# A change to a kernel

A Trainium2 kernel in Tile for eight cores. Each change is traced through the code before it is run; then its result is given, and at the end why.

## The inputs

From the reference program:

~~~python
D_MODEL = 2048
BATCH = 1
SEQ = 256
DEPTH = 2
N_META = 16
D_MIX = 2 * D_MODEL
EPS = 1e-6
POOL_WIDTH = D_MIX // 4
POOL_WINDOWS = (2, 4, 8, 16)
POOL_GROUP = POOL_WIDTH // 4
SSD_WIDTH = D_MIX // 2
SSD_HEADDIM = 64
SSD_HEADS = SSD_WIDTH // SSD_HEADDIM
SSD_GROUPS = 4
SSD_STATE = 128
SSD_CONV = 4
SSD_CHUNK = 128
SSD_CONV_DIM = SSD_WIDTH + 2 * SSD_GROUPS * SSD_STATE
ATTN_WIDTH = D_MIX // 4
ATTN_HEADDIM = 128
ATTN_HEADS = ATTN_WIDTH // ATTN_HEADDIM
ATTN_KV_HEADS = 2
IDX_HEADS = 16
IDX_HEADDIM = 64
INDEX_TOPK = 256
Q_BLOCK = 128
ROPE_THETA = 500000.0
ROPE_FRACTION = 4
SPLIT_SIZES = (POOL_WIDTH, POOL_WIDTH,
               SSD_WIDTH, SSD_CONV_DIM, SSD_HEADS,
               ATTN_HEADS * ATTN_HEADDIM,
               ATTN_KV_HEADS * ATTN_HEADDIM,
               ATTN_KV_HEADS * ATTN_HEADDIM,
               ATTN_WIDTH,
               IDX_HEADS * IDX_HEADDIM, IDX_HEADDIM, IDX_HEADS)
D_IN = sum(SPLIT_SIZES)
def setup_float32(seed: int = 0) -> dict:
    key = jax.random.key(0)
    ks = jax.random.split(key, 14)
    f = jnp.float32
    x = jax.random.normal(ks[0], (BATCH, SEQ, D_MODEL), f)
    meta_tokens = jax.random.normal(ks[1], (N_META, D_MODEL), f)
    pre_norm_w = 1.0 + 0.1 * jax.random.normal(ks[2], (DEPTH, D_MODEL), f)
    post_norm_w = 1.0 + 0.1 * jax.random.normal(ks[3], (DEPTH, D_MODEL), f)
    w_in = jax.random.normal(ks[4], (DEPTH, D_MODEL, D_IN), f) * D_MODEL ** -0.5
    pool_w = jax.random.normal(ks[5], (DEPTH, len(POOL_WINDOWS), POOL_GROUP, POOL_GROUP), f) * POOL_GROUP ** -0.5
    pool_scale = 1.0 + 0.1 * jax.random.normal(ks[6], (DEPTH, POOL_WIDTH), f)
    conv_w = jax.random.normal(ks[7], (DEPTH, SSD_CONV, SSD_CONV_DIM), f) * SSD_CONV ** -0.5
    conv_b = 0.01 * jax.random.normal(ks[8], (DEPTH, SSD_CONV_DIM), f)
    dt0 = jnp.exp(jax.random.uniform(ks[9], (DEPTH, SSD_HEADS), f)
                  * (math.log(0.1) - math.log(0.001)) + math.log(0.001))
    dt_bias = dt0 + jnp.log(-jnp.expm1(-dt0))
    a_log = jnp.log(jax.random.uniform(ks[10], (DEPTH, SSD_HEADS), f, minval=1.0, maxval=16.0))
    d_skip = 1.0 + 0.1 * jax.random.normal(ks[11], (DEPTH, SSD_HEADS), f)
    ssd_norm_w = 1.0 + 0.1 * jax.random.normal(ks[12], (DEPTH, SSD_WIDTH), f)
    w_out = jax.random.normal(ks[13], (DEPTH, D_MIX, D_MODEL), f) * D_MIX ** -0.5
    return {'x': x, 'meta_tokens': meta_tokens, 'pre_norm_w': pre_norm_w, 'post_norm_w': post_norm_w,
            'w_in': w_in, 'pool_w': pool_w, 'pool_scale': pool_scale, 'conv_w': conv_w, 'conv_b': conv_b,
            'dt_bias': dt_bias, 'a_log': a_log, 'd_skip': d_skip, 'ssd_norm_w': ssd_norm_w, 'w_out': w_out}
def setup_float32(seed=0):
    import zlib
    import numpy as np
    out = dict(_drawn_inputs(seed))
    spreads = {}
    factors = {'conv_b': 4.119}
    for name, (base, spread) in spreads.items():
        noise = np.random.default_rng([zlib.crc32(name.encode()), seed]).standard_normal(out[name].shape)
        drawn = base * np.exp(spread * noise) if base else spread * noise
        out[name] = __import__('jax').numpy.asarray(drawn.astype(out[name].dtype))
    for name, factor in factors.items():
        out[name] = (out[name] * factor).astype(out[name].dtype)
    return out
def setup_inputs():
    return {k: jnp.asarray(v).astype(jnp.bfloat16) for k, v in setup_float32(0).items()}
~~~

## The kernel

This version passes the check below. Parts that the changes do not touch are left out, as marked.

~~~python
import math
import numpy as np
import ml_dtypes
from concourse import mybir, bass
BF = mybir.dt.bfloat16
F32 = mybir.dt.float32
AF = mybir.ActivationFunctionType
OP = mybir.AluOpType
AX = mybir.AxisListType
G8 = [list(range(8))]
T = 272
TT = [(0, 128), (128, 128), (256, 16)]
D = 2048
NK = 16
# ... lines 15 to 27 left out
def _consts():
# ... lines 29 to 31 left out
    pq = np.zeros((128, 128), np.float32)
# ... lines 33 to 57 left out
    def rope(rot, d, reps):
        half = rot // 2
        inv = np.power(np.float32(500000.0), -(np.arange(half, dtype=np.float32) * 2.0 / rot)).astype(np.float32)
        ang = t.astype(np.float32)[None, :] * inv[:, None]
        c = np.ones((d, T), np.float32)
        s = np.zeros((d, T), np.float32)
        c[:half] = np.cos(ang)
        c[half:rot] = np.cos(ang)
        s[:half] = np.sin(ang)
        s[half:rot] = np.sin(ang)
        return np.tile(c, (reps, 1)), np.tile(s, (reps, 1))
# ... lines 69 to 90 left out
def kernel(tc, ins, outs):
    nc = tc.nc
    out = outs[0]
    w_in, w_out = ins["w_in"], ins["w_out"]
# ... lines 95 to 106 left out
    with es:
# ... lines 108 to 113 left out
        psT = es.enter_context(tc.psum_pool(name="psT", bufs=1))
        def ps_mm(shape, dt=F32, name="pmm"):
            return psA.tile(shape, dt, name=name, tag="mm")
        def ps_ix(shape, dt=F32, name="pix"):
            return psI.tile(shape, dt, name=name, tag="ix")
        def ps_cv(shape, dt=F32, name="pcv"):
            return psC.tile(shape, dt, name=name, tag="cv")
        def ps_at(shape, dt=F32, name="pat"):
            return psT.tile(shape, dt, name=name, tag="at")
        act_last = [None]
        def aord(i):
            if act_last[0] is not None:
                tc.add_manual_dep(i.ins, act_last[0].ins.name,
                                  mybir.DependencyInfo(mybir.DependencyClass.NoSync, mybir.DependencyReason.DATA), reason="actset")
# ... lines 128 to 134 left out
        def wdma(out_, in_, depth=3):
            i = nc.sync.dma_start(out=out_, in_=in_)
            if len(paced) >= depth:
                tc.add_manual_dep(i.ins, paced[-depth].ins.name,
                                  mybir.DependencyInfo(mybir.DependencyClass.Sync, mybir.DependencyReason.DATA), reason="pace")
            paced.append(i)
# ... lines 141 to 147 left out
        nc.sync.dma_start(out=xt[0][16:128, H0], in_=ins["x"][0, 0:112, H0])
        nc.scalar.dma_start(out=xt[1][:, H0], in_=ins["x"][0, 112:240, H0])
        nc.sync.dma_start(out=idt[:], in_=id_d[:, :])
        nc.scalar.dma_start(out=pw0[:], in_=ins["pre_norm_w"][0].rearrange("(m p) -> m p", p=128))
        nc.sync.dma_start(out=xt[0][0:16, :], in_=ins["meta_tokens"][:, :])
        nc.scalar.dma_start(out=xt[2][0:16, :], in_=ins["x"][0, 240:256, :])
        nc.sync.dma_start(out=xt[0][16:128, H1], in_=ins["x"][0, 0:112, H1])
        nc.scalar.dma_start(out=xt[1][:, H1], in_=ins["x"][0, 112:240, H1])
# ... lines 156 to 159 left out
        def C(n, w=None):
            o, k = off[n]
            return cb[:, o:o + (w or k)]
        ident, ones, identf = idt[:], C("ones"), idtf[:]
# ... lines 164 to 169 left out
        WIN = [w_in[l].rearrange("(k p) n -> p k n", p=128) for l in range(2)]
        W = [{}, {}]
        def load_w(l, name, segs, width, pieces=2):
            t = wpool.tile([128, NK, width], BF, name=f"w{l}_{name}", tag=f"w_{name}")
            W[l][name] = t
            kk = NK // pieces
# ... lines 176 to 182 stand in the diff
        kvh = sp // 4
        def load_small(l):
            t = wpool.tile([128, NK, 128], BF, name=f"w{l}_small", tag="w_small")
            W[l]["small"] = t
# ... lines 187 to 193 stand in the diff
            pr = cpool.tile([50, 128], BF, name=f"p{l}_rows")
            d = P[l]
            d["rows"] = pr
            gpar, ggrp = gp % 2, gp // 2
            ab = cpool.tile([128, 12], BF, name=f"p{l}_ab")
            for i, nm in enumerate(("a_log", "dt_bias", "d_skip")):
                q.dma_start(out=ab[:, 4 * i:4 * i + 4], in_=ins[nm][l:l + 1, bass.ds(gp * 4, 4)].broadcast_to([128, 4]))
            d["ab"] = ab
            q.dma_start(out=pr[0:16, :], in_=ins["pre_norm_w"][l].rearrange("(m p) -> m p", p=128))
            q.dma_start(out=pr[16:32, :], in_=ins["post_norm_w"][l].rearrange("(m p) -> m p", p=128))
            bcsrc = 2048 + gpar * 512 + ggrp * 128
            for i, src in enumerate((gp * 256, gp * 256 + 128, bcsrc)):
                q.dma_start(out=pr[32 + 4 * i:36 + 4 * i, :], in_=ins["conv_w"][l][:, bass.ds(src, 128)])
            q.dma_start(out=pr[44:46, :], in_=ins["conv_b"][l, bass.ds(gp * 256, 256)].rearrange("(m p) -> m p", p=128))
            q.dma_start(out=pr[46:47, :], in_=ins["conv_b"][l:l + 1, bass.ds(bcsrc, 128)])
            q.dma_start(out=pr[47:48, :], in_=ins["pool_scale"][l:l + 1, bass.ds(gp * 128, 128)])
# ... lines 210 to 216 stand in the diff
            for i in range(2):
                for hh in range(2):
                    nc.vector.tensor_copy(c[hh * 64:hh * 64 + 64, 50 + i:51 + i], d["ab"][hh * 64:hh * 64 + 64, 8 + 2 * i + hh:9 + 2 * i + hh])
            d["prew"], d["postw"] = c[:, 0:16], c[:, 16:32]
            d["cw"] = [[c[:, 32 + 4 * i + k:33 + 4 * i + k] for k in range(4)] + [c[:, 44 + i:45 + i]] for i in range(3)]
            nc.vector.tensor_scalar(out=c[:, 52:55], in0=c[:, 44:47], scalar1=40.0, scalar2=None, op0=OP.add)
            d["cb40"] = [c[:, 52 + i:53 + i] for i in range(3)]
            d["sc"] = [c[:, 47 + i:48 + i] for i in range(5)]
            dg = cpool.tile([128, 3, 4, 128], BF, name=f"diag{l}", tag="diag")
            for i in (0, 1, 2):
                eng = nc.vector if l == 0 and i < 2 else nc.gpsimd
                for k in range(4):
                    eng.tensor_scalar(out=dg[:, i, k, :], in0=ident, scalar1=d["cw"][i][k], scalar2=None, op0=OP.mult)
            d["diag"] = dg
        def load_rest(l, after=None):
            t = wpool.tile([128, 2, 128], BF, name=f"w{l}_pw")
            nc.sync.dma_start(out=t[:], in_=ins["pool_w"][l].rearrange("g c d -> (g c) d")[bass.ds(grp * 256, 256), bass.ds(par * 128, 128)].rearrange("(k p) d -> p k d", p=128))
            W[l]["pw"] = t
            t = wpool.tile([128, 4, D], BF, name=f"w{l}_out", tag=f"w_out{l}")
            W[l]["out"] = t
# ... lines 237 to 243 stand in the diff
        cf = cpool.tile([128, 4 * T], F32, name="cf")
        for i in range(4):
            nc.vector.memset(cf[:, i * T:(i + 1) * T], 1.0 - i % 2)
        pcb = cpool.tile([128, 3 * T + 34], BF, name="pcb")
# ... lines 248 to 251 left out
                nc.gpsimd.memset(Ut[:, k, :], 1.0)
                nc.gpsimd.affine_select(out=Ut[:, k, :], in_=Ut[:, k, :], pattern=[[1, T]], compare_op=OP.is_ge, fill=0.0,
                                        base=-128 * k, channel_multiplier=-1)
        def load_cols(l, nm):
# ... lines 256 to 262 stand in the diff
        load_small(0)
        load_cols(0, "iq")
        nc.sync.dma_start(out=cf[0:32, 0:2 * T], in_=cf_d[0:32, :])
        nc.sync.dma_start(out=cf[0:16, 2 * T:], in_=cf_d[32:48, :])
# ... lines 267 to 270 left out
        wdma(pcb[:], pcb_d[bass.ds(sp * 128, 128), :])
        wdma(pcf[:], pcf_d[bass.ds(sp * 128, 128), :])
        Cq, Sq, Ci, Si = (cf[:, i * T:(i + 1) * T] for i in range(4))
        es.enter_context(tc.manual_schedule(engines={mybir.EngineType.PE, mybir.EngineType.DVE}))
        prewf = cpool.tile([128, NK], F32, name="prewf")
        pw_w = ps_mm([128, T], name="pwarm")
        for _ in range(18):
            nc.tensor.matmul(pw_w[:], lhsT=wz[:, 0:128], rhs=wz[:], start=True, stop=True)
        ppw = ps_cv([128, 16], BF, name="ppw")
# ... lines 280 to 291 left out
        prr = ps_cv([128, T], name="prr")
        def first_rs():
            for i, (t0, n) in enumerate(TT):
                dr = xpool.tile([128, 128], F32, name=f"dr{i}")
                nc.vector.tensor_scalar(out=dr[:n, :n], in0=identf[:n, :n], scalar1=rs0[:n, i:i + 1], scalar2=None, op0=OP.mult)
                nc.tensor.matmul(prr[:, t0:t0 + n], lhsT=onesf[:n, :], rhs=dr[:n, :n], start=True, stop=True)
            nc.vector.tensor_copy(rsr[:].rearrange("p r f -> p (r f)"), prr[:])
        def first_u(m):
            pt = ps_ix([128, T], BF, name="ptx")
            for i, (t0, n) in enumerate(TT):
                nc.tensor.matmul(pt[:, t0:t0 + n], lhsT=xt[i][:, m * 128:(m + 1) * 128], rhs=ident[:, :n], is_transpose=True, start=True, stop=True)
            nc.vector.tensor_scalar(out=uT[:, m, :], in0=pt[:], scalar1=prewf[:, m:m + 1], scalar2=None, op0=OP.mult)
        def load_late():
            xo[0] = xpool.tile([128, D], BF, name="xo", tag="xt0")
            for nm in ("z", "aq", "pg", "ag"):
                load_cols(0, nm)
            nc.sync.dma_start(out=xo[0][0:34, :], in_=ins["x"][0, bass.ds(34 * (sp * 7 // 8) + 18 * ((sp + 7) // 8), 34), :])
            nc.sync.dma_start(out=xo[0][34:50, :], in_=ins["meta_tokens"][:, :])
            load_rest(0)
        def load_next():
            load_params(1)
            load_small(1)
            for nm in ("iq", "bc", "pv", "x", "aq", "z", "pg", "ag"):
                load_cols(1, nm)
        hT = cpool.tile([128, NK, 34], F32, name="hT")
        def own_residual():
            for hf in range(2):
                ph = ps_cv([128, 8, 34], name="ph")
# ... lines 320 to 326 stand in the diff
                self.n, self.side, self.every = 0, None, 2
            def gen(self):
                for nm, w, c0, evac in self.items:
                    ps = ps_mm([128, T], name="pproj")
                    for k in range(NK):
                        nc.tensor.matmul(ps[:], lhsT=W[cur[0]][w][:, k, c0:c0 + 128], rhs=urhs(k), start=k == 0, stop=k == NK - 1)
                        if k == NK - 1:
                            evac(ps)
                            self.done.add(nm)
# ... lines 336 to 357 left out
        def sigmoid(src, bias40, nm):
            sg = wk.tile([128, T], F32, name=nm, tag="sg", bufs=2)
            nc.scalar.activation(sg[:], src, AF.Relu, bias=bias40)
            nc.scalar.activation(sg[:], sg[:], AF.Exp, scale=-1.0, bias=c40[:])
            nc.scalar.activation(sg[:], sg[:], AF.Ln, bias=1.0)
            nc.scalar.activation(sg[:], sg[:], AF.Exp, scale=-1.0)
            return sg
        def warm(n):
            pw = ps_mm([128, T], name="pwarm")
            for _ in range(n):
                nc.tensor.matmul(pw[:], lhsT=ident, rhs=cb[:, 0:T], start=True, stop=True)
        def zp(shape, dt, name, z=None):
# ... lines 370 to 373 left out
        ALL = slice(None)
        smf = zp([128, 384], F32, "smf", ALL)
        ik_all = zp([128, T], BF, "ik_all", ALL)
        iw_r = zp([128, 8, 34], BF, "iw_r", ALL)
        pvb = zp([128, 384], BF, "pvb", (ALL, slice(T, 384)))
        ki2 = [zp([128, T], BF, "ki2a", slice(64, 128)), zp([128, T], BF, "ki2b", slice(0, 64))]
        dw_p = zp([128, 6, 66], BF, "dw", ALL)
        work_p = [zp([128, T], F32, f"work{i}", ALL if i else None) for i in range(2)]
        selm = zp([128, 384], BF, "selm", ALL)
        vraw = zp([128, 384], BF, "vraw", (ALL, slice(T, 384)))
        xs_p = zp([128, 2 * T + 112], BF, "xs", (ALL, slice(2 * T, 2 * T + 112)))
        M_p = [zp([128, 432], BF, f"M{h}", (ALL, slice(416, 432))) for h in range(4)]
        xdt = zp([128, 3, 4, 128], BF, "xdt", ALL)
        qT = zp([128, 384], BF, "qT", (ALL, slice(T, 384)))
        maskT = zp([128, 3, 384], BF, "maskT", (ALL, ALL, slice(T, 384)))
        Pt_p = [zp([128, T if q < 2 else 384], BF, f"Pt{q}", None if q < 2 else (ALL, slice(T, 384))) for q in range(3)]
        for l in range(2):
# ... lines 391 to 398 left out
            TAGS = {"bcy_all": "big1", "osb_t": "big1", "orvp": "kv_all", "orv1": "yg", "orv2": "bcg", "ot0": "E0", "ot1": "E1", "ot2": "E2", "ot3": "E3", "hb": "ub", "sq": "sqt", "sq2": "sqt", "ysq": "sqt", "selb": "rp1", "rsg": "srs", "tp": "tp", "hp": "kv_all2", "ssr": "work0", "ss_all": "work1"}
            def wt(shape, dt, name):
                return wk.tile(shape, dt, name=name, tag=TAGS.get(name, name))
            def rope(outap, x_, xb, perm, cc, s_, pst, eng=nc.vector):
                parts = [slice(0, 64), slice(64, 128)] if isinstance(outap, list) else [slice(0, 128)]
                outs_ = outap if isinstance(outap, list) else [outap]
                psw = pst([128, T], name="psw")
                nc.tensor.matmul(psw[:], lhsT=perm, rhs=xb, start=True, stop=True)
                t1 = wt([128, T], F32, "rp1")
                t2 = wt([128, T], F32, "rp2")
                eng.tensor_tensor(out=t1[:], in0=x_, in1=cc, op=OP.mult)
                nc.vector.tensor_tensor(out=t2[:], in0=psw[:], in1=s_, op=OP.mult)
                for o_, q_ in zip(outs_, parts):
                    i_ = eng.tensor_tensor(out=o_, in0=t1[q_], in1=t2[q_], op=OP.add)
                return i_
# ... lines 414 to 418 left out
            kv_all = wt([64, 8, T], BF, "kv_all")
# ... lines 420 to 423 left out
            hold = {}
            def ev_small(ps):
                nc.vector.tensor_tensor(out=smb[:], in0=ps[:], in1=rrow, op=OP.mult)
                with tc.collective(replica_groups=G8, shared_outs=[ik_all[0:64, :], iw_r[0:2]], sems=1, stream="a") as cc:
                    (rc,) = cc.sems
                    inc = cc.remote_dma_broadcast_einops(ik_all[0:64, :], smb[96:104, :], remote_sem=rc, repeat="R p f -> S (R p) f")
                    inc += cc.remote_dma_broadcast_einops(iw_r[0:2], smb[104:106, :].rearrange("p (s f) -> p s f", s=8), remote_sem=rc, rearrange="R p S f -> S p R f")
# ... lines 431 to 452 left out
            def ev_silu(outap, nm):
                def f(ps):
                    zr = wt([128, T], BF, nm)
                    nc.vector.tensor_tensor(out=zr[:], in0=ps[:], in1=rrow, op=OP.mult)
                    sg = sigmoid(zr[:], c40[:], "sg" + nm)
                    nc.gpsimd.tensor_tensor(out=outap, in0=zr[:], in1=sg[:], op=OP.mult)
                return f
            tiles = {"small": ("small", 0, ev_small), "iq": ("iq", 0, ev_iq), "bc": ("bc", 0, ev_x(2)), "pv": ("pv", 0, ev_pv),
                     "x0": ("x", 0, ev_x(0)), "x1": ("x", 128, ev_x(1)),
                     "z0": ("z", 0, ev_silu(zs[:, 0, :], "zr0")), "z1": ("z", 128, ev_silu(zs[:, 1, :], "zr1")), "aq": ("aq", 0, ev_aq),
                     "pg": ("pg", 0, ev_gate("pg")), "ag": ("ag", 0, ev_gate("ag"))}
# ... lines 464 to 466 left out
            order = ["small", "iq", "bc", "pv", "x0", "x1"] if l else ["x0", "x1", "small", "iq", "bc", "pv"]
            order += ["z0", "z1", "aq", "pg", "ag"]
            bg = Bg([(nm,) + tiles[nm] for nm in order])
            end = {nm: 16 * (i + 1) for i, nm in enumerate(order)}
            S, I, B, V, X0, X1, AQ = (end[nm] for nm in ("small", "iq", "bc", "pv", "x0", "x1", "aq"))
            events = []
            def on(pos):
                def deco(f):
                    events.append((pos, len(events), f))
                    return f
                return deco
            chunks = [(0, 3), (3, 3), (6, 2)]
            Es, dws, rws, Ms, Pts = [], {}, [], [], []
            n_ = {}
# ... lines 481 to 484 left out
            if l == 0:
# ... lines 486 to 490 left out
                on(28)(first_rs)
                on(28)(lambda: ev_x(0)(stash[0]))
                on(30)(lambda: prep_params(0))
            @on(S)
            def _():
                nc.gpsimd.tensor_tensor(out=crs[:], in0=Cq, in1=rrow, op=OP.mult)
                nc.gpsimd.tensor_tensor(out=srs[:], in0=Sq, in1=rrow, op=OP.mult)
            @on(S + 20)
            def _():
                pdt = ps_cv([128, 3, 4], name="pdt")
# ... lines 501 to 503 left out
                nc.vector.tensor_tensor(out=dtr[:], in0=pdt[:], in1=p["ab"][:, 4:8].unsqueeze(1).broadcast_to([128, 3, 4]), op=OP.add)
# ... lines 505 to 508 left out
                n_["dtr"], n_["dab"] = dtr, dab
                n_["Aex"] = wt([128, 4], F32, "Aex")
                aord(nc.scalar.activation(n_["Aex"][:], p["ab"][:, 0:4], AF.Exp))
            @on(S + 28)
            def _():
                dt = n_["dt"] = wt([128, 3, 4], F32, "dt")
                nc.vector.scalar_tensor_tensor(out=dt[:], in0=n_["dtr"][:], scalar=0.0, in1=n_["dab"][:], op0=OP.max, op1=OP.add)
                da = wt([128, 3, 4], F32, "da")
                nc.vector.scalar_tensor_tensor(out=da[:], in0=dt[:], scalar=-1.0, in1=n_["Aex"][:].unsqueeze(1).broadcast_to([128, 3, 4]), op0=OP.mult, op1=OP.mult)
                n_["dab16"] = wt([128, 3, 4], BF, "dab16")
                nc.vector.tensor_copy(n_["dab16"][:], da[:])
            @on(S + 34)
            def _():
                ccol = n_["ccol"] = wt([128, 3, 4], F32, "ccol")
                pcc = ps_cv([128, 3, 4], name="pcc")
                for b, (s0, sn) in enumerate(TT):
                    for i in range(b + 1):
                        nc.tensor.matmul(pcc[:sn, b, :], lhsT=U[:, i, s0:s0 + sn], rhs=n_["dab16"][:, i, :], start=i == 0, stop=i == b)
                nc.vector.tensor_copy(ccol[:, 0:2, :], pcc[:, 0:2, :])
                nc.vector.tensor_copy(ccol[:16, 2, :], pcc[:16, 2, :])
            def decay(h):
                ccol = n_["ccol"]
                pd = ps_cv([128, T], name="pd")
                for i, (t0, n) in enumerate(TT):
                    nc.tensor.matmul(pd[:, t0:], lhsT=n_["dab16"][:, i, h:h + 1].broadcast_to([128, 128]), rhs=U[:, i, t0:], start=i == 0, stop=i == 2)
                nd = wk.tile([128, 432], F32, name=f"nd{h}", tag="nd", bufs=2)
                E = wt([128, 432], BF, f"E{h}")
                for i, (t0, n) in enumerate(TT):
                    o = (0, 272, 416)[i]
                    nc.scalar.activation(nd[:n, o:o + T - t0], pd[:n, t0:], AF.Relu, scale=-1.0, bias=ccol[:n, i, h:h + 1])
                nc.scalar.activation(E[:, 0:416], nd[:, 0:416], AF.Exp, scale=-1.0)
# ... lines 540 to 546 stand in the diff
                with tc.collective(replica_groups=G8, shared_outs=[qi_r[:]], sems=1, stream="b") as cc:
                    (rc,) = cc.sems
                    inc = cc.remote_dma_broadcast_einops(qi_r[:], qi[:], remote_sem=rc, rearrange="R p S f -> S p R f")
                    cc.wait_inc(rc, inc, acquire=[qi_r[:]])
                with tc.collective(replica_groups=G8, shared_outs=[kv_all[:]], sems=1, stream="a") as cc:
                    (rc,) = cc.sems
                    inc = cc.remote_dma_broadcast_einops(kv_all[:], smb[0:64, :], remote_sem=rc, repeat="R p f -> S p R f")
                    cc.wait_inc(rc, inc, acquire=[kv_all[:]])
            @on(I + 20)
            def _():
                pk1 = ps_ix([128, T], name="pk1")
                nc.tensor.matmul(pk1[:], lhsT=C("dk"), rhs=ik_all[:], start=True, stop=True)
                ki_done = rope([ki2[0][0:64], ki2[1][64:128]], pk1[:], ik_all[:], C("pk"), Ci, Si, ps_ix)
                if l == 1:
                    load_rest(1, ki_done)
                pw_ = ps_ix([128, 3, 2], name="pw_")
                wcol = wt([128, 3, 2], F32, "wcol")
                for c, (r0, nr) in enumerate(chunks):
                    nc.tensor.matmul(pw_[:nr * 34, c, :], lhsT=iw_r[:, r0:r0 + nr, :].rearrange("p r f -> p (r f)"), rhs=ident[:, 0:2], start=True, stop=True)
                nc.vector.tensor_copy(wcol[:102, 0:2, :], pw_[:102, 0:2, :])
                nc.vector.tensor_copy(wcol[:68, 2, :], pw_[:68, 2, :])
                for h2 in range(2):
                    for c, (r0, nr) in enumerate(chunks):
                        dw = dw_p[:, 3 * h2 + c, :]
                        nc.gpsimd.tensor_scalar(out=dw[:nr * 34, 0:34], in0=C("delta")[:nr * 34, :], scalar1=wcol[:nr * 34, c, h2:h2 + 1], scalar2=None, op0=OP.mult)
                        dws[h2, c] = dw
            def conv(i, c0, c1, outap):
                @on(c0)
                def _():
                    pc = ps_cv([128, T], name="pconv")
                    for k in range(4):
                        nc.tensor.matmul(pc[:], lhsT=p["diag"][:, i, k, :], rhs=xps[i][:, k:k + T], start=k == 0, stop=k == 3)
                    n_["pc", i] = pc, sigmoid(pc[:], p["cb40"][i], f"sgc{i}")
# ... lines 580 to 586 stand in the diff
                    n_["bcy_all"] = wt([128, 2, 8, T], BF, "bcy_all")
                dst = n_["bcy_all"][:, kind]
                with tc.collective(replica_groups=G8, shared_outs=[dst], sems=1, stream="b") as cc:
                    (rc,) = cc.sems
                    inc = cc.remote_dma_broadcast_einops(dst, bcy[:, kind, :], remote_sem=rc, repeat="R p f -> S p R f")
                    cc.wait_inc(rc, inc, acquire=[dst])
            on(B + 17)(lambda: share(0))
            conv(0, X0 + (10 if l else 24), X0 + (24 if l else 38), xs[:, 0, :])
            conv(1, X1 + (10 if l else 16), X1 + (24 if l else 30), xs[:, 1, :])
            def score(h2, c, r0, nr):
                m = nr * 34
# ... lines 598 to 604 stand in the diff
                    on(I + 28 + 2 * (3 * h2 + c))(lambda a=(h2, c, r0, nr): score(*a))
            work = [w_[:34, :] for w_ in work_p]
            m8 = [wt([34, 8], F32, f"m8{i}") for i in range(2)]
            selb = wt([34, T], F32, "selb")
            def topk_steps():
# ... lines 610 to 615 left out
                nc.vector.tensor_scalar(out=selb[:], in0=work[0], scalar1=-2.0e38, scalar2=NEG, op0=OP.is_gt, op1=OP.mult)
# ... lines 617 to 619 left out
            @on(I + 42)
            def _():
                psc = ps_ix([66, T], name="psc")
                for i, (rw, m, dw) in enumerate(rws):
                    nc.tensor.matmul(psc[:], lhsT=dw[:m, :], rhs=rw[:m, :], start=i == 0, stop=i == 5)
                nc.vector.tensor_tensor(out=work[0], in0=psc[:34, :], in1=pcf[:34, :T], op=OP.add)
                bg.side = topk_steps()
                bg.every = 3 if l else 2
            @on(V + 5)
            def _():
                pvt_ps = ps_cv([128, 3, 128], BF, name="pvt_ps")
                pvt = n_["pvt"] = wt([128, 3, 128], BF, "pvt")
                for i in range(3):
                    nc.tensor.transpose(pvt_ps[:, i, :], pvb[:, i * 128:(i + 1) * 128], ident)
                nc.scalar.copy(pvt[:], pvt_ps[:])
            @on(V + 11)
            def _():
                py = ps_cv([128, T], name="py")
                for i, (t0, n) in enumerate(TT):
                    nc.tensor.matmul(py[:, t0:], lhsT=n_["pvt"][:, i, :], rhs=pcb[:, i * T + t0:(i + 1) * T], start=i == 0, stop=i == 2)
                nc.scalar.copy(bcy[:, 1, :], py[:])
                share(1)
            @on(I + 52)
# ... lines 643 to 652 stand in the diff
                pv = ps_at([128, 3, 128], BF, name="pv")
                for i in range(3):
                    nc.tensor.transpose(pv[:, i, :], vraw[:, i * 128:(i + 1) * 128], ident)
                nc.scalar.copy(vt[:], pv[:])
# ... lines 657 to 668 stand in the diff
                nc.vector.tensor_copy(bcg[:, 0], n_["bcy_all"][:, 0, bass.ds((vp // 2) * 2, 2), :])
            @on(G + 3)
            def _():
                bcg = n_["bcg"]
                Bt, Ct = bcg[:, 0, 0], bcg[:, 0, 1]
                gps = ps_cv([128, 432], name="gps")
                nc.tensor.matmul(gps[:, 0:272], lhsT=Bt[:, 0:128], rhs=Ct, start=True, stop=True)
                nc.tensor.matmul(gps[:, 272:416], lhsT=Bt[:, 128:256], rhs=Ct[:, 128:272], start=True, stop=True)
                nc.tensor.matmul(gps[:, 416:432], lhsT=bcg[:, 0].rearrange("p a t -> p (a t)")[:, 256:384], rhs=Ct[:, 256:272], start=True, stop=True)
                gmk = wt([128, 432], BF, "gmk")
                nc.vector.tensor_tensor(out=gmk[:, 0:272], in0=gps[:, 0:272], in1=Ut[:, 0, :], op=OP.mult)
                nc.vector.tensor_tensor(out=gmk[:, 272:416], in0=gps[:, 272:416], in1=Ut[:, 1, 128:272], op=OP.mult)
# ... lines 681 to 692 stand in the diff
                    for j in range(2):
                        nc.tensor.transpose(px[:, i, j * 128:(j + 1) * 128], xs_p[:, j * T + i * 128:j * T + (i + 1) * 128], ident)
                for hh in range(2):
                    nc.vector.tensor_tensor(out=xdt[:, :, hh::2, hh * 64:hh * 64 + 64], in0=px[:].rearrange("p i (h c) -> p i h c", h=4)[:, :, hh::2, :],
                                            in1=n_["dt"][:, :, hh::2].unsqueeze(3).broadcast_to([128, 3, 2, 64]), op=OP.mult)
            yg = wt([128, 2, T], F32, "yg")
            ysq = wt([128, 2, T], BF, "ysq")
            def ssd_out(i):
                pyd = ps_cv([128, T], name="pyd")
# ... lines 702 to 707 left out
                nc.vector.scalar_tensor_tensor(out=yg[:, i, :], in0=xs[:, i, :], scalar=p["sc"][3 + i], in1=pyd[:], op0=OP.mult, op1=OP.add)
            def ssd_gate(i):
                nc.vector.tensor_tensor(out=yg[:, i, :], in0=yg[:, i, :], in1=zs[:, i, :], op=OP.mult)
                nc.scalar.activation(ysq[:, i, :], yg[:, i, :], AF.Square)
            for i in range(2):
                on(Q + 3 * i)(lambda i=i: ssd_out(i))
                on(Q + 5 + 3 * i)(lambda i=i: ssd_gate(i))
            @on(Q + 14)
            def _():
                pss = ps_cv([128, T], name="pss")
                for i in range(2):
                    nc.tensor.matmul(pss[:], lhsT=ones, rhs=ysq[:, i, :], start=i == 0, stop=i == 1)
                ssr, ss_all = work_p[0][0:1, :], work_p[1][0:8, :]
                nc.vector.tensor_copy(ssr, pss[0:1, :])
                with tc.collective(replica_groups=G8, shared_outs=[ss_all], sems=1, stream="b") as cc:
# ... lines 723 to 729 stand in the diff
                pms = ps_ix([128, 3, 34], name="pms")
                for i in range(3):
                    nc.tensor.matmul(pms[:, i, :], lhsT=selm[:, i * 128:(i + 1) * 128], rhs=ident[:, :34], start=True, stop=True)
                mts = wt([128, 102], BF, "mts")
                nc.vector.tensor_copy(mts[:], pms[:].rearrange("p a b -> p (a b)"))
                mt_all = wt([128, 8, 102], BF, "mt_all")
                with tc.collective(replica_groups=G8, shared_outs=[mt_all[:]], sems=1, stream="a") as cc:
                    (rc,) = cc.sems
                    inc = cc.remote_dma_broadcast_einops(mt_all[:], mts[:], remote_sem=rc, repeat="R p f -> S p R f")
# ... lines 739 to 741 left out
            @on(AQ + 4)
            def _():
                rope(qT[:, :T], hold["aq"][:], aqb[:], C("pq"), crs[:], srs[:], ps_at)
            @on(AQ + 12)
            def _():
                for qt, (q0, qn) in enumerate(TT):
                    kend = q0 + qn
                    pl = ps_ix([128, T], name="pl")
                    nc.tensor.matmul(pl[:, :kend], lhsT=qT[:, q0:q0 + 128], rhs=n_["kT"][:, :kend], start=True, stop=False)
# ... lines 751 to 756 left out
                    nc.vector.tensor_scalar(out=st[:qn, 1:2], in0=st[:qn, 0:1], scalar1=-scale, scalar2=None, op0=OP.mult)
# ... lines 758 to 760 left out
            @on(AQ + 20)
            def _():
                for Pt, st, qn, kend in Pts:
                    nc.vector.reciprocal(st[:qn, 3:4], st[:qn, 2:3])
                    nc.vector.tensor_scalar(out=Pt[:qn, :kend], in0=Pt[:qn, :kend], scalar1=st[:qn, 3:4], scalar2=None, op0=OP.mult)
            @on(AQ + 25)
            def _():
                ptp = ps_at([128, 3, T], BF, name="ptp")
# ... lines 769 to 774 left out
            mix = wt([128, 4, T], BF, "mix")
            @on(AQ + 6)
            def _():
                nc.vector.tensor_copy(n_["bcg"][:, 1], n_["bcy_all"][:, 1, bass.ds((vp // 2) * 2, 2), :])
            @on(AQ + 18)
            def _():
                pz = n_["pz"] = ps_cv([128, T], name="pz")
                for i in range(2):
                    nc.tensor.matmul(pz[:], lhsT=Wl["pw"][:, i, :], rhs=n_["bcg"][:, 1, i], start=i == 0, stop=i == 1)
            @on(AQ + 25)
            def _():
                prs = ps_cv([128, T], name="prs")
                nc.tensor.matmul(prs[:], lhsT=pcf[:, T:T + 128], rhs=work_p[1][:], start=True, stop=True)
# ... lines 788 to 815 stand in the diff
            sq = wt([128, 4, 136], BF, "sq")
            t1 = wt([128, 16, 34], F32, "nt1")
            if l == 0:
                hp = wt([128, 16, 34], F32, "hp")
                tp = wt([128, 16, 34], F32, "tp")
            def reduce(pc):
                pr_ = ps_cv([128, 136], name="pred")
                for r in range(8):
                    nc.tensor.matmul(pr_[:], lhsT=ident, rhs=orv[pc][:, r, :], start=r == 0, stop=r == 7)
                nc.scalar.activation(sq[:, pc, :], pr_[:], AF.Square)
                nc.vector.tensor_tensor(out=t1[:, pc * 4:pc * 4 + 4, :], in0=pr_[:].rearrange("p (m f) -> p m f", m=4),
                                        in1=p["postw"][:, pc * 4:pc * 4 + 4].unsqueeze(2).broadcast_to([128, 4, 34]), op=OP.mult)
                if l == 0:
                    nc.vector.tensor_tensor(out=tp[:, pc * 4:pc * 4 + 4, :], in0=t1[:, pc * 4:pc * 4 + 4, :],
                                            in1=P[1]["prew"][:, pc * 4:pc * 4 + 4].unsqueeze(2).broadcast_to([128, 4, 34]), op=OP.mult)
            for pc in range(4):
                for m4 in range(4):
                    m = pc * 4 + m4
# ... lines 834 to 837 left out
                    for k in range(k0, 4):
                        nc.tensor.matmul(po_[:], lhsT=Wl["out"][:, k, m * 128:(m + 1) * 128], rhs=mix[:, k, :], start=k == 0, stop=k == 3)
                    dst = osb_t[:, pc, :, m4 * 34:(m4 + 1) * 34]
                    src = po_[:].rearrange("p (s f) -> p s f", s=8)
                    if m % 2:
                        nc.scalar.copy(dst, src)
                    else:
                        nc.vector.tensor_copy(dst, src)
                with tc.collective(replica_groups=G8, shared_outs=[orv[pc]], sems=1, stream="ab"[pc % 2]) as cc:
                    (rc,) = cc.sems
                    inc = cc.remote_dma_broadcast_einops(orv[pc], osb_t[:, pc], remote_sem=rc, rearrange="R p S f -> S p R f")
                    cc.wait_inc(rc, inc, acquire=[orv[pc]])
                if pc == 2:
                    reduce(0)
            if l == 0:
                nc.vector.tensor_tensor(out=hp[:], in0=hT[:], in1=P[1]["prew"].unsqueeze(2).broadcast_to([128, 16, 34]), op=OP.mult)
            ptok1 = ps_at([128, 34], name="ptok")
            def tok_mm(pt, sqt, ms):
                for m in ms:
                    nc.tensor.matmul(pt[:], lhsT=ones, rhs=sqt[:, m // 4, (m % 4) * 34:(m % 4 + 1) * 34], start=m == 0, stop=m == 15)
            def tok_rs(pt, r):
                aord(nc.scalar.activation(r, pt[:], AF.Ln, bias=epst[:], scale=1.0 / D))
# ... lines 860 to 869 left out
            def bc_(a, nm):
                return a[:].unsqueeze(1).broadcast_to([128, nm, 34])
            if l == 0:
# ... lines 873 to 876 left out
                for h in range(2):
                    nc.vector.tensor_tensor(out=tp[:, H[h], :], in0=tp[:, H[h], :], in1=bc_(r1, 8), op=OP.mult)
                for h in range(2):
                    nc.vector.tensor_tensor(out=ub[:, h], in0=tp[:, H[h], :], in1=hp[:, H[h], :], op=OP.add)
                    with tc.collective(replica_groups=G8, shared_outs=[u_all[h][:]], sems=1, stream="ab"[h]) as cc:
                        (rc,) = cc.sems
                        inc = cc.remote_dma_broadcast_einops(u_all[h][:], ub[:, h].rearrange("p m f -> p (m f)"), remote_sem=rc, repeat="R p f -> S p R f")
                        cc.wait_inc(rc, inc, acquire=[u_all[h][:]])
                warm(8)
                for h in range(2):
                    nc.vector.tensor_tensor(out=t1[:, H[h], :], in0=t1[:, H[h], :], in1=bc_(r1, 8), op=OP.mult)
                for h in range(2):
                    nc.vector.tensor_tensor(out=hT[:, H[h], :], in0=hT[:, H[h], :], in1=t1[:, H[h], :], op=OP.add)
                    aord(nc.scalar.activation(sq2[:, 2 * h:2 * h + 2, :], hT[:, H[h], :].rearrange("p (a m) f -> p a (m f)", a=2), AF.Square))
# ... lines 891 to 896 left out
                with tc.collective(replica_groups=G8, shared_outs=[rsr[:]], sems=1, stream="a") as cc:
                    (rc,) = cc.sems
                    inc = cc.remote_dma_broadcast_einops(rsr[:], r2[:], remote_sem=rc, repeat="R p f -> S p R f")
                    cc.wait_inc(rc, inc, acquire=[rsr[:]])
            else:
# ... lines 902 to 912 left out
                for a in range(4):
# ... lines 914 to 921 left out
                    with tc.collective(replica_groups=G8, shared_outs=[oq[a]], sems=1, stream="ab"[a % 2]) as cc:
                        (rc,) = cc.sems
                        inc = cc.remote_dma_broadcast_einops(oq[a], ot[:], remote_sem=rc, repeat="R p f -> S p R f")
# ... lines 925 to 928 left out
~~~

## The check

Each version is built for the chip and then run in the instruction-level simulator with its race detector on. The run must end, and the outputs must be finite and agree with the reference within bounds. A version can fail by a data race, a semaphore race, a deadlock, NaN or inf, wrong values, a read of memory that it has not written, or a refusal by the build. The simulator fills memory that was never written with NaN and refuses most reads of bytes that still belong to an earlier tile. Tile gives a tile its slot at its first write; tiles of one tag take their slots in the order in which the code first writes them, while other ready work may be reordered; a deadlock over slots is found when the kernel is built.

## Change 1, to the kernel above

~~~diff
--- before.py
+++ after.py
@@ -176,7 +176,7 @@
             for (dst, src, n) in segs:
                 for pc in range(pieces):
                     wdma(t[:, pc * kk:(pc + 1) * kk, dst:dst + n],
-                         WIN[l][:, pc * kk:(pc + 1) * kk, bass.ds(src, n)], depth=3 if l == 0 else 2)
+                         WIN[l][:, pc * kk:(pc + 1) * kk, bass.ds(src, n)], depth=2 if pieces == 4 and l == 0 else 3)
         par = sp % 2
         grp = sp // 2
         qd = sp % 4
@@ -187,7 +187,7 @@
             nc.vector.memset(t[:, :, 64:128], 0.0)
             for (dst, src, n) in ((0, 8224 + (qd // 2) * 256 + kvh * 128 + (qd % 2) * 64, 64),
                                   (64, 7168 + sp * 4, 4), (96, 10784 + sp * 8, 8), (104, 10848 + sp * 2, 2)):
-                wdma(t[:, :, dst:dst + n], WIN[l][:, :, bass.ds(src, n)], depth=8 if l == 0 else 2)
+                wdma(t[:, :, dst:dst + n], WIN[l][:, :, bass.ds(src, n)], depth=8 if l == 0 else 3)
         P = [{}, {}]
         def load_params(l):
             q = nc.gpsimd
@@ -210,7 +210,7 @@
             q.dma_start(out=pr[48:50, :], in_=ins["ssd_norm_w"][l, bass.ds(gp * 256, 256)].rearrange("(m p) -> m p", p=128))
         def prep_params(l):
             d = P[l]
-            pt = ps_cv([128, 50], BF, name="ppar")
+            pt = (ps_at if l else ps_cv)([128, 50], BF, name="ppar")
             nc.tensor.transpose(pt[:], d["rows"][:], ident[:50, :50])
             c = cpool.tile([128, 56], F32, name=f"p{l}_cols")
             nc.vector.tensor_copy(c[:, 0:50], pt[:])
@@ -237,7 +237,7 @@
             for h in range(2):
                 cs = slice(h * 1024, (h + 1) * 1024)
                 for i, r0 in enumerate((sp * 128, sp * 256 + 1024, sp * 256 + 1152, sp * 128 + 3072)):
-                    wdma(t[:, i, cs], w_out[l][bass.ds(r0, 128), cs], depth=3 if l == 0 else 2)
+                    wdma(t[:, i, cs], w_out[l][bass.ds(r0, 128), cs], depth=3)
                     if after is not None:
                         tc.add_manual_dep(paced[-1].ins, after.ins.name,
                                           mybir.DependencyInfo(mybir.DependencyClass.Sync, mybir.DependencyReason.DATA), reason="hold")
@@ -256,7 +256,7 @@
             c0, n = {"iq": (sp * 128 + 9760, 128), "bc": (par * 512 + grp * 128 + 6144, 128), "pv": (sp * 128, 128),
                      "x": (sp * 256 + 4096, 256), "aq": (sp * 128 + 7200, 128), "z": (sp * 256 + 2048, 256),
                      "pg": (sp * 128 + 1024, 128), "ag": (sp * 128 + 8736, 128)}[nm]
-            load_w(l, nm, [(0, c0, n)], n)
+            load_w(l, nm, [(0, c0, n)], n, pieces=4 if l or nm in ("aq", "pg", "ag") else 2)
         xo = [None]
         load_params(0)
         load_cols(0, "x")
@@ -320,7 +320,7 @@
                 for m8 in range(8):
                     m = hf * 8 + m8
                     nc.tensor.matmul(ph[:, m8, :], lhsT=xo[0][:50, m * 128:(m + 1) * 128], rhs=pcb[:50, 3 * T:3 * T + 34], start=True, stop=True)
-                nc.vector.tensor_copy(hT[:, hf * 8:(hf + 1) * 8, :], ph[:])
+                nc.scalar.copy(hT[:, hf * 8:(hf + 1) * 8, :], ph[:])
         class Bg:
             def __init__(self, items):
                 self.items, self.done, self.g = list(items), set(), self.gen()
@@ -540,7 +540,7 @@
                 nc.scalar.activation(E[:16, 416:432], nd[:16, 416:432], AF.Exp, scale=-1.0)
                 Es.append(E)
             for h in range(4):
-                on((S + 36 + 4 * h) if h < 2 else I + 36 + 4 * h)(lambda h=h: decay(h))
+                on((S + 36 + 4 * h) if h < 2 and l else I + 43 + 3 * h)(lambda h=h: decay(h))
             @on(I + 6)
             def _():
                 rope(qi[:].rearrange("p s f -> p (s f)"), hold["iq"][:], iqb[:], C("pi"), Ci, Si, ps_ix)
@@ -580,7 +580,7 @@
                 @on(c1)
                 def _():
                     pc, sg = n_["pc", i]
-                    nc.vector.scalar_tensor_tensor(out=outap, in0=pc[:], scalar=p["cw"][i][4], in1=sg[:], op0=OP.add, op1=OP.mult)
+                    n_["silu", i] = nc.vector.scalar_tensor_tensor(out=outap, in0=pc[:], scalar=p["cw"][i][4], in1=sg[:], op0=OP.add, op1=OP.mult)
             conv(2, B + 6, B + 17, bcy[:, 0, :])
             def share(kind):
                 if kind == 0:
@@ -598,7 +598,10 @@
                 pr = ps_ix([128, T], name="pr")
                 nc.tensor.matmul(pr[:m, :], lhsT=qi_r[:, r0:r0 + nr, :].rearrange("p r f -> p (r f)"), rhs=ki2[h2][:], start=True, stop=True)
                 rw = wt([128, T], BF, f"rw{h2}{c}")
-                nc.vector.tensor_scalar(out=rw[:m, :], in0=pr[:m, :], scalar1=0.0, scalar2=None, op0=OP.max)
+                if c == 1:
+                    nc.scalar.activation(rw[:m, :], pr[:m, :], AF.Relu)
+                else:
+                    nc.vector.tensor_scalar(out=rw[:m, :], in0=pr[:m, :], scalar1=0.0, scalar2=None, op0=OP.max)
                 rws.append((rw, m, dws[h2, c]))
             for h2 in range(2):
                 for c, (r0, nr) in enumerate(chunks):
@@ -643,10 +646,10 @@
             def _():
                 kraw = n_["kraw"] = wt([128, T], BF, "kraw")
                 kv4 = (gp // 4) * 4
-                nc.gpsimd.tensor_copy(kraw[0:64, :], kv_all[:, bass.ds(kv4, 1), :].rearrange("p a t -> p (a t)"))
-                nc.gpsimd.tensor_copy(kraw[64:128, :], kv_all[:, bass.ds(kv4 + 1, 1), :].rearrange("p a t -> p (a t)"))
-                nc.gpsimd.tensor_copy(vraw[0:64, :T], kv_all[:, bass.ds(kv4 + 2, 1), :].rearrange("p a t -> p (a t)"))
-                nc.gpsimd.tensor_copy(vraw[64:128, :T], kv_all[:, bass.ds(kv4 + 3, 1), :].rearrange("p a t -> p (a t)"))
+                for dst, slot in ((kraw[0:64, :], 0), (kraw[64:128, :], 1), (vraw[0:64, :T], 2), (vraw[64:128, :T], 3)):
+                    i_ = nc.gpsimd.tensor_copy(dst, kv_all[:, bass.ds(kv4 + slot, 1), :].rearrange("p a t -> p (a t)"))
+                    tc.add_manual_dep(i_.ins, n_["silu", 2].ins.name,
+                                      mybir.DependencyInfo(mybir.DependencyClass.Sync, mybir.DependencyReason.DATA), reason="order")
             @on(I + 64)
             def _():
                 vt = n_["vt"] = wt([128, 3, 128], BF, "vt")
@@ -657,12 +660,11 @@
             @on(I + 64)
             def _():
                 n_["kT"] = wt([128, T], BF, "kT")
-                rope(n_["kT"][:], n_["kraw"][:], n_["kraw"][:], C("pq"), Cq, Sq, ps_at, nc.gpsimd)
+                rope(n_["kT"][:], n_["kraw"][:], n_["kraw"][:], C("pq"), Cq, Sq, ps_ix, nc.gpsimd)
             if l == 0:
                 on(I)(load_next)
-                on(AQ + 24)(lambda: prep_params(1))
-                on(AQ + 16)(own_residual)
-            G = B + 40
+                on(AQ + 1)(own_residual)
+            G = B + (42 if l == 0 else 44)
             @on(G)
             def _():
                 bcg = n_["bcg"] = wt([128, 2, 2, T], BF, "bcg")
@@ -681,12 +683,12 @@
                 nc.vector.tensor_tensor(out=gmk[:16, 416:432], in0=gps[:16, 416:432], in1=Ut[:16, 2, 256:272], op=OP.mult)
                 for h in range(4):
                     M = M_p[h]
-                    eng = nc.vector if h < 3 else nc.gpsimd
+                    eng = nc.vector if h < 2 else nc.gpsimd
                     eng.tensor_tensor(out=M[:, 0:416], in0=Es[h][:, 0:416], in1=gmk[:, 0:416], op=OP.mult)
                     eng.tensor_tensor(out=M[:16, 416:432], in0=Es[h][:16, 416:432], in1=gmk[:16, 416:432], op=OP.mult)
                     Ms.append(M)
-            Q = max(G + 20, X1 + 36)
-            @on(max(Q - 8, X1 + 28))
+            Q = max(G + 20, X1 + 40)
+            @on(Q - 8)
             def _():
                 px = ps_cv([128, 3, 256], BF, name="px")
                 for i in range(3):
@@ -723,7 +725,7 @@
                     (rc,) = cc.sems
                     inc = cc.remote_dma_broadcast_einops(ss_all, ssr, remote_sem=rc, repeat="R p f -> S (R p) f")
                     cc.wait_inc(rc, inc, acquire=[ss_all])
-            K = I + 42 + (54 if l else 34)
+            K = I + 42 + (58 if l else 34)
             @on(K)
             def _():
                 bg.flush()
@@ -788,28 +790,34 @@
                 rsg = wt([128, T], F32, "rsg")
                 aord(nc.scalar.activation(rsg[:], prs[:], AF.Ln, bias=epst[:], scale=1.0 / 512))
                 aord(nc.scalar.activation(rsg[:], rsg[:], AF.Exp, scale=-0.5))
-                zp = wt([128, T], BF, "pgs")
-                nc.vector.scalar_tensor_tensor(out=zp[:], in0=n_["pz"][:], scalar=p["sc"][0], in1=hold["pg"][:], op0=OP.mult, op1=OP.mult)
-                nc.vector.tensor_tensor(out=mix[:, 0, :], in0=zp[:], in1=hold["pgs"][:], op=OP.mult)
-                for i in range(2):
-                    nc.vector.scalar_tensor_tensor(out=mix[:, 1 + i, :], in0=yg[:, i, :], scalar=p["sc"][1 + i], in1=rsg[:], op0=OP.mult, op1=OP.mult)
+                n_["rsg"] = rsg
             for pos, _i, f in sorted(events, key=lambda e: e[:2]):
                 bg.to(pos)
                 f()
             bg.to(176)
+            rsg = n_["rsg"]
+            zp = wt([128, T], BF, "pgs")
+            nc.vector.scalar_tensor_tensor(out=zp[:], in0=n_["pz"][:], scalar=p["sc"][0], in1=hold["pg"][:], op0=OP.mult, op1=OP.mult)
+            nc.vector.tensor_tensor(out=mix[:, 0, :], in0=zp[:], in1=hold["pgs"][:], op=OP.mult)
+            for i in range(2):
+                nc.vector.scalar_tensor_tensor(out=mix[:, 1 + i, :], in0=yg[:, i, :], scalar=p["sc"][1 + i], in1=rsg[:], op0=OP.mult, op1=OP.mult)
             po_at = ps_at([128, T], name="po")
             for kt, (k0, kn) in enumerate(TT):
                 nc.tensor.matmul(po_at[:, k0:], lhsT=n_["vt"][:, kt, :], rhs=PT[:, kt, k0:], start=kt == 0, stop=kt == 2)
             def obank(m):
-                return (ps_mm if m % 5 in (0, 2) else ps_ix)([128, T], name="pout")
+                if m in (5, 6):
+                    return ps_cv([128, T], name="pout")
+                return (ps_mm if (m if m < 5 else m - 7) % 5 in (0, 2) else ps_ix)([128, T], name="pout")
             pre = {}
-            for m in range(5):
+            for m in range(7):
                 pre[m] = obank(m)
                 for k in range(3):
                     nc.tensor.matmul(pre[m][:], lhsT=Wl["out"][:, k, m * 128:(m + 1) * 128], rhs=mix[:, k, :], start=k == 0, stop=False)
             zo = wt([128, T], BF, "ags")
             nc.vector.tensor_tensor(out=zo[:], in0=po_at[:], in1=hold["ag"][:], op=OP.mult)
             nc.vector.tensor_tensor(out=mix[:, 3, :], in0=zo[:], in1=hold["ags"][:], op=OP.mult)
+            if l == 0:
+                prep_params(1)
             osb_t = wt([128, 4, 8, 136], BF, "osb_t")
             orvp = wt([128, 2, 8, 136], BF, "orvp")
             orv = [orvp[:, 0], wt([128, 8, 136], BF, "orv1")[:], wt([128, 8, 136], BF, "orv2")[:], orvp[:, 1]]
~~~

### Trace

1. Hunks in order.
- `load_w`: pace depth becomes 2 for four-piece layer-0 loads, else 3. `load_small` and `load_rest`: depth 2 becomes 3 for layer 1.
- `prep_params`: layer 1's `ppar` moves from tag "cv" to "at".
- `load_cols`: four pieces for layer 1 and for aq, pg, ag.
- `own_residual`: the `hT` copy moves from VectorE to ScalarE, and its event from AQ+16 to AQ+1.
- `decay`: positions change. `conv` stores its last instruction. `score`: c == 1 goes to ScalarE.
- kv copies: a loop with a Sync dependency. The `kT` rope uses "ix".
- G, Q, the `px` event and K move; `M` for h = 2 goes to GpSimd.
- The mix writes move behind `bg.to(176)`; `pre` grows to 7 tiles, two in "cv"; `prep_params(1)` follows mix 3.

2. Loads. With `pieces=4`, `kk = NK // pieces` is 4. Trip 0 covers k 0 to 3, trip 2 covers 8 to 11, trip 3 covers 12 to 15. All 16 rows are filled. Each pace edge points to `paced[-depth]`, an earlier DMA, so no new edge points forward. The Trainium skill denies completion order between DMAs, but consumers wait on the tile's writers, so a looser pace exposes no unlanded bytes.

3. Positions. Layer 0 order gives X0=16, X1=32, S=48, I=64, B=80, V=96, AQ=144. Layer 1 gives S=16, I=32, B=48, V=64, X0=80, X1=96, AQ=144.
- G is 122 in layer 0 and 92 in layer 1.
- Q is max(142, 72)=142 and max(112, 136)=136.
- K is 140 and 132.

4. Is `Es` complete and in order at G+3? Layer 0 decays run at 107, 110, 113, 116, and G+3 is 125. Layer 1 decays run at 52, 56, 81, 84, and G+3 is 95. `ccol` and `dab16` come at S+34, which is 82 and 50, and S+28, which is earlier. `Es.append(E)` therefore sees h = 0, 1, 2, 3. Both sequences hold.

5. Are the "cv" tiles over-held at the moved events? The pool's `bufs` is left out. The two new `pre` tiles and the overlap of conv 0 (40 to 54) with conv 1 (48 to 62) in layer 0 both want two.
- Layer 0: conv 2 holds one from 86 to 97, and the decays now begin after it. `gps` comes at 125, `px` at 134, `pyd` at 142 and 145, `ph` at 145, `pss` at 156, `pz` at 162, `prs` at 169.
- Layer 1: conv 2 runs 54 to 65 with `pd` at 56 beside it; conv 0 runs 90 to 104 with `gps` at 95 beside it.
- `pz` is now held past 176. After 162 the only printed "cv" claim before 176 is `prs`, whose readers are the two-step `rsg` activation's first op. Two slots suffice.

6. Do `pre[5]` and `pre[6]` deadlock? They need the slots of `pz` and `prs`. `pz` is read by `scalar_tensor_tensor(out=zp[:], in0=n_["pz"][:]`, which is written before the `pre` loop and waits for nothing after it. `prs` is read by the Ln activation of the AQ+25 event. The `k in range(3)` matmuls need `mix[:, 0..2]`, also written before. The next "cv" claim is `reduce(0)` at `pc == 2`, while m = 5 and 6 are finished and copied in pc 1. For m = 7 the index `m - 7` is 0, so "mm", after m = 0's copy; m = 8 takes "ix" after m = 1. How `po_` and `k0` are chosen stands in left-out lines 834 to 837, and no fault can be shown there.

7. Accumulation flags of `pre`. Each group starts with `start=k == 0` and finishes at `stop=k == 3`. By the Trainium skill's PSUM page, a `first_mm` clears has-written bits of its whole bank on the quadrants it writes, here all four, so another group started in the same bank would spoil it. Each `pout` is its own bank-padded tile, and seven distinct tiles are open, so no second start falls into an open bank.

8. `prep_params(1)`. The "at" tag holds `po_at`, read by the `zo` multiply just before. `ppar` is next, then `ptok1`. On TensorE the transpose stands behind the `pre` matmuls and waits for `zo`; `zo` needs only `po_at`. VectorE's copy of `pt` stands after the mix 3 write, so the k = 3 matmuls have their operand. The first printed readers of `P[1]` are `reduce(0)`'s `prew` and `hp`, both later. `diag` of layer 1 replaces layer 0's, last read by conv 2 at 86. No circle forms.

9. Does `own_residual` at 145 find `xo`? `load_late` writes it by DMA; the call's position is left out. The Sync queue could matter if layer 1's loads stood ahead, since `w1_pg` reuses a tag read by projections ending at 160. But `load_late` also issues layer 0's z and aq tiles, whose projections TensorE must run before 145. Within `load_late` the xo DMA follows only layer-0 loads into tiles first used by layer 0. A stall is possible, and nothing printed shows a cycle. `nc.scalar.copy` from fp32 PSUM to fp32 SBUF is legal; each `ph` is 8*34*4 = 1088 bytes, inside a bank.

10. The kv dependency. `n_["silu", 2]` is set at B+17, 97 and 65; it is read at I+52, 116 and 84. The key exists within the same layer's `n_`. The edge runs from VectorE to a later GpSimd copy, and the silu op does not read `kraw`. The four slots match the old targets 0 to 3.

11. Operands moved between engines. `nc.scalar.activation(rw[:m, :], pr[:m, :], AF.Relu)` reads PSUM and writes bf16 SBUF, which ScalarE may do. `M` for h = 2 has `Es`, `gmk` and `M_p` in SBUF, so GpSimd never touches PSUM. In the `kT` rope the PSUM read stays `nc.vector.tensor_tensor(out=t2[:], in0=psw[:]`; only the pool differs.

12. Lifetimes of the delayed mix. `rsg` sits in tag "srs", whose next printed tile is layer 1's. `yg` shares its tag with `orv1`, first written after the mix reads in code order. If the pg gate's sigmoid tile comes from `sg` with bufs=2, then pg and ag are the only two alive; `ev_gate` is left out. The "pgs" pairing itself is the old pair of instructions in the same mutual order.

13. The name `zp`. The assignment now rebinds the helper `zp` in the kernel's scope. Every printed call of that helper (`smf` to `Pt_p`) stands before `for l in range(2)`, so layer 1 does not meet a tile in place of a function in printed code. `rsg = n_["rsg"]` is set by the event at 169 before the read.

14. Q, K and the collectives. `xs` is complete at 62 and 120, before `px` at 134 and 128. `ssr` uses `work_p[0]` at 156 and 150, after the top-k flush at 140 and 132. The per-stream order is kept: "b" has qi, share 0, share 1, ss; "a" has small, kv, mask. `selb` still falls between the kT rope and the aq rope at 148 on tag "rp1".

15. Weighing. No fault follows from a printed line. The riskiest new access is the pair of `pre` tiles in "cv", closed by the `zp` read of `pz` and the Ln read of `prs` preceding them. The remaining risk lies in lines 834 to 837 and the time of `load_late`. A pass is forecast.

Verdict before the run: it passes the check (chance of passing: 86 in 100).

### Result

The version passed the check.

## Why change 1 passed

A near version deadlocked:

~~~text
concourse.bass_interp.DeadlockException: Deadlock detected!
Tile ppar_1173 (needed by I-1174, InstMatmult from kernel.py::214) is waiting for a slot of tag 'at' of pool 'psT' (bufs=1); all of that tag's slots are held by po_1141.
If the tiles on a line above must be live at the same time, raise bufs= for their tag or give some of them another tag.
Core 0, ins I-1176, InstTensorCopy from kernel.py::216 deadlocked waiting for instruction I-1174, InstMatmult from kernel.py::214 to complete in instruction I-1176
Core 0, ins I-1177, InstTensorCopy from kernel.py::219 deadlocked waiting for instruction I-1176, InstTensorCopy from kernel.py::216 to start in instruction I-1177
[cut]
~~~

From that version to this one:

~~~diff
--- before.py
+++ after.py
@@ -814,9 +814,9 @@
                 for k in range(3):
                     nc.tensor.matmul(pre[m][:], lhsT=Wl["out"][:, k, m * 128:(m + 1) * 128], rhs=mix[:, k, :], start=k == 0, stop=False)
-            if l == 0:
-                prep_params(1)
             zo = wt([128, T], BF, "ags")
             nc.vector.tensor_tensor(out=zo[:], in0=po_at[:], in1=hold["ag"][:], op=OP.mult)
             nc.vector.tensor_tensor(out=mix[:, 3, :], in0=zo[:], in1=hold["ags"][:], op=OP.mult)
+            if l == 0:
+                prep_params(1)
             osb_t = wt([128, 4, 8, 136], BF, "osb_t")
             orvp = wt([128, 2, 8, 136], BF, "orvp")
~~~

The tight place is tag "at", since `psT` is opened with `bufs=1`. `po_at` fills that slot until `nc.vector.tensor_tensor(out=zo[:], in0=po_at[:], ...)` has read it. The change also puts layer 1's `ppar` on "at", through `(ps_at if l else ps_cv)`, and calls `prep_params(1)` in the mix tail.

What holds is the call's place after the `zo` and `mix[:, 3, :]` writes. `tc.manual_schedule(engines={mybir.EngineType.PE, mybir.EngineType.DVE})` likely keeps VectorE in code order, so the multiply that frees the slot stands ahead of the copy `nc.vector.tensor_copy(c[:, 0:50], pt[:])`.

The near version calls `prep_params(1)` before `zo`. Its message says that `ppar_1173`, needed by I-1174, waits for the slot held by `po_1141`, and that the copy I-1176 waits for I-1174. The next copy, I-1177, waits for I-1176 to start. The message is cut before the `zo` multiply, but in code order that multiply stands behind these copies on VectorE, so the slot's only printed release waits for the slot's next user.

The deciding rule comes from the code and the message: one slot, and its release must not be queued behind an instruction that needs it. The passing run settles nothing about the chip.

The trace in hindsight. The forecast was right. Step 8 decided it: `po_at` is "read by the `zo` multiply just before", and VectorE's copy comes later.

One phrase there is false: "`zo` needs only `po_at`". The multiply also reads `hold["ag"]`; this makes no circle.

The positions recounted in steps 3 and 4 hold.

Steps resting on left-out lines: 5 (`bufs` of the "cv" pool), 6 (how `po_` and `k0` are chosen), 9 (where `load_late` is called), 12 (`ev_gate`), and 14's claim that `selb` falls after the kT rope, because the length of `topk_steps` is not fully printed.

The pass settles for the build and the simulator that the "cv" slots, the `xo` load and the `sg` tiles raise no fault. It does not show the unseen lines themselves.

To carry over. When a tile is moved to a PSUM tag with one buffer, check that the last reader of the tag's previous tile stands, on its in-order engine, ahead of every instruction that waits for the new tile.
